# A change to a kernel

A Trainium2 kernel in Tile. Each change is traced through the code before it is run; then its result is given, and at the end why.

## The inputs

From the reference program:

~~~python
D_MODEL = 2048
BATCH = 1
SEQ = 256
DEPTH = 1
HEAD_DIM = 128
SB_HEADS = D_MODEL // (2 * HEAD_DIM)
RET_HEADS = D_MODEL // (2 * HEAD_DIM)
SB_WIDTH = SB_HEADS * HEAD_DIM
RET_WIDTH = RET_HEADS * HEAD_DIM
MIX_WIDTH = SB_WIDTH + RET_WIDTH
IN_WIDTH = 4 * SB_WIDTH + 4 * RET_WIDTH
Q_BLOCK = 128
RET_CHUNK = 128
ROPE_BASE = 10000.0
EPS = 1e-6
DEPTH_2 = 2
N_MEM = 256
SC_WIDTH = 1024
SC_KERNEL = 3
SSD_HEADS = 32
SSD_HEAD_DIM = 64
SSD_WIDTH = SSD_HEADS * SSD_HEAD_DIM
SSD_STATE = 128
SSD_GROUPS = 4
SSD_CONV = 4
SSD_CHUNK = 128
SSD_CONV_DIM = SSD_WIDTH + 2 * SSD_GROUPS * SSD_STATE
DT_MIN = 0.001
DT_MAX = 0.1
MLA_HEADS = 16
MLA_Q_RANK = 768
MLA_KV_RANK = 512
MLA_NOPE = 128
MLA_ROPE = 64
MLA_V = 128
MLA_WIDTH = MLA_HEADS * MLA_V
ROPE_THETA = 10000.0
MEM_HEADS = 4
MEM_HEAD_DIM = 128
MEM_WIDTH = MEM_HEADS * MEM_HEAD_DIM
EVEN_SPLITS = (SC_WIDTH, SC_WIDTH, SC_WIDTH, SC_WIDTH,
               SSD_WIDTH, SSD_CONV_DIM, SSD_HEADS, MEM_WIDTH, MEM_WIDTH)
def setup_inputs(seed=0):
    out = dict(first_inputs(seed))
    for name, value in second_inputs(seed + 1).items():
        if name != "x":
            out[name + "_2"] = value
    return out
def setup_inputs(seed=0):
    import zlib
    import numpy as np
    out = dict(_drawn_inputs(seed))
    spreads = {}
    factors = {'norm_gain': 3.391,
     'sb_q_gain': 8.0,
     'sb_k_gain': 8.0,
     'ret_norm_gain': 7.405,
     'mem_norm_w_2': 8.0,
     'ssd_conv_b_2': 7.192,
     'mem_k0_2': 4.096,
     'mem_v0_2': 3.28,
     'norm1_w_2': 6.436,
     'mla_q_norm_w_2': 8.0,
     'mla_kv_norm_w_2': 8.0,
     'mem_k1_2': 3.47,
     'mem_v1_2': 2.791}
    for name, (base, spread) in spreads.items():
        noise = np.random.default_rng([zlib.crc32(name.encode()), seed]).standard_normal(out[name].shape)
        drawn = base * np.exp(spread * noise) if base else spread * noise
        out[name] = __import__('jax').numpy.asarray(drawn.astype(out[name].dtype))
    for name, factor in factors.items():
        out[name] = (out[name] * factor).astype(out[name].dtype)
    return out
~~~

## The kernel

This version passes the check below. Parts that the changes do not touch are left out, as marked.

~~~python
import math
from collections import deque
from contextlib import ExitStack
import numpy as np
import concourse.bass as bass
import concourse.tile as tile
from concourse import mybir
from concourse._compat import with_exitstack
F32 = mybir.dt.float32
F32R = mybir.dt.float32r
BF16 = mybir.dt.bfloat16
I32 = mybir.dt.int32
AF = mybir.ActivationFunctionType
ALU = mybir.AluOpType
AX = mybir.AxisListType
PSUM = bass.MemoryType.PSUM
P = 128
S = 256
D = 2048
KD = D // P
EPS = 1e-6
NEG = -1e30
LOGEXP = "natural_log_exp_and_others"
SILU = "silu_and_others"
C_ID, C_ONE, C_U, C_TRI, C_ROT, C_NEGS, C_NEGC, C_NEGQ, C_RC, C_RS, C_ID2, C_INV = (
    0, 128, 256, 384, 512, 640, 768, 896, 1024, 1152, 1408, 1440)
C_W = 1441
# ... lines 28 to 61 left out
PARAMS = [
# ... lines 63 to 68 left out
def body(ctx, tc, a, out, dbg=None):
    nc = tc.nc
    PE, ACT, DVE, POOL, SP = nc.tensor, nc.scalar, nc.vector, nc.gpsimd, nc.sync
    cst = ctx.enter_context(tc.tile_pool(name="cst", bufs=1))
    rpool = ctx.enter_context(tc.tile_pool(name="r", bufs=6))
    wpool = ctx.enter_context(tc.tile_pool(name="w", bufs=5))
    apool = ctx.enter_context(tc.tile_pool(name="a", bufs=98))
    bpool = ctx.enter_context(tc.tile_pool(name="b", bufs=16))
    tpool = ctx.enter_context(tc.tile_pool(name="t", bufs=12))
    pjp = ctx.enter_context(tc.tile_pool(name="pj", bufs=4, space=PSUM))
    msp = ctx.enter_context(tc.tile_pool(name="ms", bufs=4, space=PSUM))
    ctx.enter_context(tc.manual_schedule())
    uid = [0]
    def nm(s):
        uid[0] += 1
        return f"{s}_{uid[0]}"
    def A(dt=F32, cols=S):
        return apool.tile([P, cols], dt, tag="A", name=nm("A"))
    def B(shape=(P, 512), dt=F32):
        return bpool.tile(list(shape), dt, tag="B", name=nm("B"))
    def T(n=8):
        return tpool.tile([P, n], F32, tag="T", name=nm("T"))
    def PJ():
        return pjp.tile([P, 512], F32, tag="pj", name=nm("pj"))
    def MS():
        return msp.tile([P, 512], F32, tag="ms", name=nm("ms"))
    def R():
        return rpool.tile([P, 1024], F32, tag="wr", name=nm("wr"))
    def W(kind):
        return wpool.tile([P, 1024], F32R, tag=kind, name=nm(kind))
    def f32(x):
        return x.bitcast(F32)
    def debug(name, ap):
        if dbg is not None and name in dbg:
            nc.scalar.dma_start(dbg[name], ap)
    K = cst.tile([P, C_W], F32, name="K")
    ACT.dma_start(K, a["k_consts"])
    ident = K[:, C_ID:C_ID + P]
    ones = K[:, C_ONE:C_ONE + P]
# ... lines 108 to 113 left out
    prm = cst.tile([P, nparam], F32, name="prm")
    pcol = {}
    c0 = 0
    for name, n in PARAMS:
        pcol[name] = c0
# ... lines 119 to 129 left out
        pr = B((P, P))
# ... lines 131 to 135 left out
    def pv(name, j):
        return prm[:, pcol[name] + j:pcol[name] + j + 1]
    identb = cst.tile([P, P], BF16, name="identb")
    DVE.tensor_copy(identb, ident)
    negb = cst.tile([P, 3, P], BF16, name="negb")
    DVE.tensor_copy(negb, K[:, C_NEGS:C_NEGS + 3 * P].rearrange("p (a b) -> p a b", a=3))
    NEGS, NEGC, NEGQ = (negb[:, j, :] for j in range(3))
    id2 = cst.tile([64, 32], F32R, name="id2")
    DVE.tensor_copy(id2, K[0:64, C_ID2:C_ID2 + 32])
    for g, pr in prows:
        n = g[-1][1] + g[-1][2]
        ps = MS()
        PE.transpose(ps[:, 0:n], pr[0:n], ident[0:n, 0:n])
        b0 = pcol[g[0][0]]
        DVE.tensor_copy(prm[:, b0:b0 + n], ps[:, 0:n])
    table = [None]
    def act(out, in_, func, **kw):
        need = {AF.Exp: LOGEXP, AF.Ln: LOGEXP, AF.Silu: SILU, AF.Sin: SILU}.get(func)
        if need is not None and table[0] != need:
            ACT.preload_act_table_set(need)
            table[0] = need
        ACT.activation(out, in_, func, **kw)
    side = []
    clock = [0]
    def spawn(gen, delay=0):
        side.append([clock[0] + 1 + delay, gen])
    def advance(e):
        try:
            d = next(e[1])
        except StopIteration:
            side.remove(e)
            return
        e[0] = clock[0] + (2 if d is None else d)
    def step():
        clock[0] += 1
        late = sum(1 for e in side if e[0] <= clock[0])
        for _ in range(2 if late > 3 else 1):
            for e in side:
                if e[0] <= clock[0]:
                    advance(e)
                    break
    def force():
        assert side
        advance(min(side, key=lambda e: e[0]))
    def drain():
        while side:
            force()
    def need(lst, i):
        v = lst[i]
        while v is None:
            force()
            v = lst[i]
        return v
    class Lazy:
        def __init__(self, n):
            self.v, self.make, self.n = [None] * n, None, 0
        def __getitem__(self, i):
            while self.n <= min(i + 2, len(self.v) - 1):
                m = min(2, len(self.v) - self.n)
                self.v[self.n:self.n + m] = self.make(range(self.n, self.n + m))
                self.n += m
            return self.v[i]
    class Chunk:
        def __init__(self, src, k0, nk, c0, nc_):
            self.src, self.k0, self.nk, self.c0, self.nc = src, k0, nk, c0, nc_
            self.raw = None
        def dma(self):
            if self.raw is None:
                n = self.nk * self.nc
                self.raw = R()[:, 0:n].rearrange("p (k c) -> p k c", k=self.nk)
                SP.dma_start(
                    self.raw,
                    self.src[self.k0 * P:(self.k0 + self.nk) * P, self.c0:self.c0 + self.nc]
                    .rearrange("(k p) c -> p k c", p=P),
                )
            return self.raw
    class Part:
        weight = 1
        def __init__(self, chunk, k0, n, perm, fn):
            self.chunk, self.k0, self.n, self.perm, self.fn = chunk, k0, n, perm, fn
            self.hi = None
        def load(self):
            if self.hi is not None:
                return
            ch, n = self.chunk, self.n
            o = self.k0 - ch.k0
            raw = ch.dma()[:, o:o + n]
            m, views = (ch.nc, [(lambda x: x, lambda x: x)]) if self.perm is None else self.perm
            hi = W("wh")[:, 0:n * m].rearrange("p (k c) -> p k c", k=n)
            lo = W("wl")[:, 0:n * m].rearrange("p (k c) -> p k c", k=n)
            for fi, fo in views:
                ACT.copy(fo(hi), fi(raw))
            for fi, fo in views:
                DVE.tensor_sub(fo(lo), fi(raw), fo(f32(hi)))
            self.hi, self.lo = hi, lo
        def compute(self):
            self.fn(self)
            self.hi = self.lo = False
    class Do:
        weight = 0
        def __init__(self, fn):
            self.fn = fn
        def load(self):
            pass
        def compute(self):
            self.fn()
    LOOK = 3
    def run(parts):
        for i, p in enumerate(parts):
            seen = 0
            for q in parts[i:]:
                q.load()
                seen += q.weight
                if seen > LOOK:
                    break
            p.compute()
            if isinstance(p, Part):
                step()
    prog = []
    def product(src, kts, c0, ncols, x, begin, mms, evac, perm=None):
        m = ncols if perm is None else perm[0]
        cmax = min(1024 // ncols, 4) if ncols > 64 else 16
        pmax = min(1024 // m, cmax)
        if cmax % pmax:
# ... lines 260 to 262 left out
        i = 0
        while i < len(kts):
            n = 1
            while n < cmax and i + n < len(kts) and kts[i + n] == kts[i] + n:
                n += 1
            ch = Chunk(src, kts[i], n, c0, ncols)
            for j in range(0, n, pmax):
                pn = min(pmax, n - j)
                def fn(part, i0=i + j, pn=pn):
                    if i0 == 0:
                        st["s"] = begin()
                    xs = [need(x, part.k0 + k) for k in range(pn)]
                    mms(st["s"], part, xs, i0 == 0, i0 + pn == len(kts))
                    if i0 + pn == len(kts):
                        evac(st["s"])
                parts.append(Part(ch, kts[i] + j, pn, perm, fn))
            i += n
        return parts
    def fm_mm(o, part, k, c, xs, start, stop):
        xh, xl = xs[k]
        wh, wl = part.hi[:, k, c:c + P], part.lo[:, k, c:c + P]
        PE.matmul(o, wh, xh, start=start, stop=False)
        PE.matmul(o, wh, xl, start=False, stop=False)
        PE.matmul(o, wl, xh, start=False, stop=stop)
    def tm_mm(o, part, k, t, cv, xs, start, stop):
        xh, xl = (v[:, t * P:t * P + P] for v in xs[k])
        wh, wl = cv(part.hi[:, k]), cv(part.lo[:, k])
        PE.matmul(o, xh, wh, start=start, stop=False)
        PE.matmul(o, xh, wl, start=False, stop=False)
        PE.matmul(o, xl, wh, start=False, stop=stop)
    def fm_jobs(src, kts, c0, ncols, x, evac, perm=None):
        nf = (ncols if perm is None else perm[0]) // P
        def begin():
            return [PJ() for _ in range((nf + 1) // 2)]
        def tile_of(ps, f):
            return ps[f // 2][:, (f % 2) * S:(f % 2) * S + S]
        def mms(ps, part, xs, first, last):
            n = len(xs)
            seq = [(f, k) for f in range(nf) for k in range(n)] if last else [
                (f, k) for k in range(n) for f in range(nf)]
            for f, k in seq:
                fm_mm(tile_of(ps, f), part, k, f * P, xs, first and k == 0 and f % 2 == 0,
                      last and k == n - 1 and (f % 2 == 1 or f == nf - 1))
        def fin(ps):
            evac([tile_of(ps, f) for f in range(nf)])
        return product(src, list(kts), c0, ncols, x, begin, mms, fin, perm)
    def tm_jobs(src, kts, c0, ncols, x, evac):
        one = 2 * ncols <= 512
        def begin():
            return [PJ()] if one else [PJ(), PJ()]
        def tile_of(ps, t):
            return ps[0][:, t * ncols:(t + 1) * ncols] if one else ps[t][:, 0:ncols]
        def mms(ps, part, xs, first, last):
            n = len(xs)
            for k in range(n):
                for t in range(2):
                    tm_mm(tile_of(ps, t), part, k, t, lambda w: w, xs,
                          first and k == 0 and not (one and t),
                          last and k == n - 1 and not (one and not t))
        def fin(ps):
            evac([tile_of(ps, t) for t in range(2)])
        return product(src, list(kts), c0, ncols, x, begin, mms, fin)
    KS = range(KD)
    def split(*srcs):
        r = [(A(F32R), A(F32R)) for _ in srcs]
        for (hi, lo), x in zip(r, srcs):
            ACT.copy(hi, x)
        for (hi, lo), x in zip(r, srcs):
            DVE.tensor_sub(lo, x, f32(hi))
        return r
    def split_scaled(xs, gains):
        r = [(A(F32R), A(F32R)) for _ in xs]
        for (hi, lo), x, g in zip(r, xs, gains):
            ACT.activation(hi, x, AF.Copy, scale=g)
        for (hi, lo), x, g in zip(r, xs, gains):
            DVE.scalar_tensor_tensor(lo, x, g, f32(hi), ALU.mult, ALU.subtract)
        return r
    def times(pss, row):
        r = []
        for ps in pss:
            t = A()
            DVE.tensor_tensor(t, ps, row, ALU.mult)
            r.append(t)
        return r
    def copies(pss):
        r = []
        for i, ps in enumerate(pss):
            t = A()
            (DVE.tensor_copy if i % 2 else ACT.copy)(t, ps)
            r.append(t)
        return r
    def rstd_of(ss, n, scale):
        v, y, t = T(n), T(n), T(n)
        DVE.tensor_scalar(v, ss, scale, EPS, ALU.mult, ALU.add)
        act(y, v, AF.Ln)
        act(y, y, AF.Exp, scale=-0.5)
        DVE.tensor_mul(t, v, y)
        DVE.tensor_mul(t, t, y)
        DVE.tensor_scalar(t, t, -0.5, 1.5, ALU.mult, ALU.add)
        DVE.tensor_mul(y, y, t)
        return y
    def ssq_add(ss, sq, first, last):
        for t in range(2):
            PE.matmul(ss[:, t:t + 1], sq[:, t * P:t * P + P], ones[:, 0:1],
                      start=first and t == 0, stop=last and t == 1)
    def bcast_rows(r):
        ps = MS()
        for t in range(2):
            PE.matmul(ps[:, t * P:t * P + P], r[:, t:t + 1].to_broadcast([P, P]), ident,
                      start=True, stop=True)
        return ps[:, 0:S]
    def square(x):
        sq = A()
        ACT.activation(sq, x, AF.Square)
        return sq
    def norm_rows(ss, n):
        return bcast_rows(rstd_of(ss[:, 0:2], 2, 1.0 / n))
    def norm_both(ss, n, rows, cols):
        r = rstd_of(ss[:, 0:2], 2, 1.0 / n)
        DVE.tensor_copy(cols, r)
        yield 1
        DVE.tensor_copy(rows, bcast_rows(r))
    def load_T(src):
        tiles = [A() for _ in range(KD)]
        for c in range(4):
            raws = []
            for t in range(2):
                raw = B()
                SP.dma_start(raw, src[t * P:t * P + P, c * 512:c * 512 + 512])
                raws.append(raw)
            for f in range(0, 4, 2):
                ps = MS()
                for j in range(2):
                    for t in range(2):
                        PE.transpose(ps[:, j * S + t * P:j * S + t * P + P],
                                     raws[t][:, (f + j) * P:(f + j) * P + P], ident)
                for j in range(2):
                    (ACT.copy if j else DVE.tensor_copy)(tiles[4 * c + f + j], ps[:, j * S:j * S + S])
        return tiles
    mem_x, h_x = Lazy(KD), Lazy(KD)
    xT = [None] * KD
    rmem, cmem = A(), cst.tile([P, 2], F32, name="cmem")
    def do_mem():
        memT = load_T(a["mem_2"].rearrange("b s d -> (b s) d"))
        mem_x.make = lambda fs: split_scaled([memT[f] for f in fs], [pv("mem_norm_w_2", f) for f in fs])
        spawn(norm_mem(memT))
    def norm_mem(memT):
        ss = MS()
        for f in range(0, KD, 4):
            sqs = [square(memT[f + i]) for i in range(4)]
            yield 1
            for i in range(4):
                ssq_add(ss, sqs[i], f + i == 0, f + i == KD - 1)
        yield from norm_both(ss, D, rmem, cmem)
    xn = [None] * KD
    def do_x():
        xT[:] = load_T(a["x"].rearrange("b s d -> (b s) d"))
        spawn(norm_x())
    def norm_x():
        ss = MS()
        for f in range(0, KD, 4):
            sqs = [square(xT[f + i]) for i in range(4)]
            yield 1
            for i in range(4):
                ssq_add(ss, sqs[i], f + i == 0, f + i == KD - 1)
        r = rstd_of(ss[:, 0:2], 2, 1.0 / D)
        yield 1
        rb = bcast_rows(r)
        for f in range(0, KD, 4):
            xn[f:f + 4] = times(xT[f:f + 4], rb)
            yield 1
    cs = cst.tile([P, KD], F32, name="cs")
    act(cs, prm[:, pcol["c"]:pcol["c"] + KD], AF.Silu)
    w_ada = a["w_ada"].rearrange("l k c -> (l k) c")
    mod = cst.tile([P, 48], F32, name="mod")
    class Ada:
        def __init__(self, c0, alloc, w):
            self.c0, self.alloc, self.w = c0, alloc, w
        def load(self, k):
            raw = R()
            SP.dma_start(raw, w_ada[k * P:k * P + P, self.c0:self.c0 + 1024])
            raw2 = R()
            SP.dma_start(raw2, w_ada[k * P:k * P + P, self.c0 + 1024:self.c0 + 2048])
            return raw, raw2
        def add(self, k, raw):
            n = 2048 // self.w
            if k == 0:
                self.acc = [self.alloc() for _ in range(n)]
            for j in range(n):
                r = raw[j * self.w // 1024][:, j * self.w % 1024:j * self.w % 1024 + self.w]
                if k == 0:
                    DVE.tensor_scalar(self.acc[j], r, cs[:, 0:1], None, ALU.mult)
                else:
                    DVE.scalar_tensor_tensor(self.acc[j], r, cs[:, k:k + 1], self.acc[j],
                                             ALU.mult, ALU.add)
        def finish(self):
            ps = MS()
            for j in range(16):
                c = j * P
                PE.matmul(ps[:, j:j + 1], self.acc[c // self.w][:, c % self.w:c % self.w + P],
                          ones[:, 0:1], start=True, stop=True)
            f0 = self.c0 // P
            b0 = pcol["b_ada"] + f0
            DVE.tensor_tensor(mod[:, f0:f0 + 16], ps[:, 0:16], prm[:, b0:b0 + 16], ALU.add)
    class AdaRow:
        weight = 2
        def __init__(self, ad, k):
            self.ad, self.k, self.raw = ad, k, None
        def load(self):
            if self.raw is None:
                self.raw = self.ad.load(self.k)
        def compute(self):
            self.ad.add(self.k, self.raw)
    ada = [Ada(0, B, 512), Ada(2048, B, 512)]
    kmem = [[None] * 4 for _ in range(2)]
    vmem = [[None] * 2 for _ in range(2)]
    def mem_k_evac(l):
        def evac(pss):
            kmem[l][:] = times(pss, rmem)
        return evac
    def mem_v_evac(l):
        def evac(pss):
            for t in range(2):
                v = B()
                ACT.activation(v, pss[t], AF.Copy, scale=cmem[:, t:t + 1])
                vmem[l][t] = v
        return evac
    mem_jobs = []
    for l, (wk, wv) in enumerate((("mem_k0_2", "mem_v0_2"), ("mem_k1_2", "mem_v1_2"))):
        mem_jobs += fm_jobs(a[wk], KS, 0, 512, mem_x, mem_k_evac(l))
        mem_jobs += tm_jobs(a[wv], KS, 0, 512, mem_x, mem_v_evac(l))
    amul = cst.tile([P, KD], F32, name="amul")
    def do_mod():
        for ad in ada:
            ad.finish()
        DVE.scalar_tensor_tensor(amul, mod[:, 16:32], 1.0,
                                 prm[:, pcol["norm_gain"]:pcol["norm_gain"] + KD], ALU.add, ALU.mult)
        def make(fs):
            ts = []
            for f in fs:
                t = A()
                DVE.tensor_scalar(t, need(xn, f), amul[:, f:f + 1], mod[:, f:f + 1], ALU.mult, ALU.add)
                ts.append(t)
            return split(*ts)
        h_x.make = make
    prog.append(Do(do_mem))
    rows = [AdaRow(ad, k) for k in range(KD) for ad in ada]
    m = 4
    prog += mem_jobs[:m]
    prog.append(Do(do_x))
    while rows:
        prog += rows[:4]
        rows = rows[4:]
        prog += mem_jobs[m:m + 3]
        m += 3
    prog.append(Do(do_mod))
    prog += mem_jobs[m:]
    w_in = a["w_in"].rearrange("l k c -> (l k) c")
    w_out = a["w_out"].rearrange("l k c -> (l k) c")
    isd = float(1.0 / np.sqrt(128.0))
    gq = cst.tile([P, 2], F32, name="gq")
    DVE.tensor_scalar(gq[:, 0:1], pv("sb_q_gain", 0), isd, None, ALU.mult)
    q_sb, k_sb, v_sb, q_r, k_r, v_r = ([None, None] for _ in range(6))
    o_sb = [None] * 8
    o_r = [None] * 8
    cat = [None] * 16
    def qk_norm_evac(dst, g):
        def evac(ps):
            ss = T(8)
            for t in range(2):
                sq = B()
                ACT.activation(sq, ps[t], AF.Square)
                DVE.tensor_reduce(ss[:, t * 4:t * 4 + 4], sq.rearrange("p (h d) -> p h d", h=4),
                                  AX.X, ALU.add)
            r = rstd_of(ss, 8, 1.0 / 128)
            o = []
            for t in range(2):
                q = B()
                DVE.tensor_tensor(q.rearrange("p (h d) -> p h d", h=4),
                                  ps[t].rearrange("p (h d) -> p h d", h=4),
                                  r[:, t * 4:t * 4 + 4].unsqueeze(2).to_broadcast([P, 4, P]), ALU.mult)
                o.append(q)
            dst[g] = o
        return evac
    def copy_evac(dst, g, then=None):
        def evac(ps):
            o = []
            for t in range(2):
                v = B()
                ACT.copy(v, ps[t])
                o.append(v)
            dst[g] = o
            if then is not None:
                then()
        return evac
    def rot_evac(dst, g):
        def evac(ps):
            o = []
            for t in range(2):
                m, n = B(), B()
                ACT.copy(m, ps[t])
                x4 = m.rearrange("p (h e d) -> p h e d", h=4, e=2)
                n4 = n.rearrange("p (h e d) -> p h e d", h=4, e=2)
                for e in range(2):
                    DVE.tensor_tensor(n4[:, :, e], x4[:, :, 1 - e],
                                      rs[:, t, e].unsqueeze(1).to_broadcast([P, 4, 64]), ALU.mult)
                m8 = m.rearrange("p (h d) -> p h d", h=8)
                POOL.tensor_tensor(m8, m8, rc[:, t].unsqueeze(1).to_broadcast([P, 8, 64]), ALU.mult)
                POOL.tensor_tensor(m, m, n, ALU.add)
                o.append(m)
            dst[g] = o
        return evac
    def qk_T(q, k, h):
        ps = MS()
        c = (h % 4) * P
        for t in range(2):
            PE.transpose(ps[:, t * P:t * P + P], q[h // 4][t][:, c:c + P], ident)
            PE.transpose(ps[:, S + t * P:S + t * P + P], k[h // 4][t][:, c:c + P], ident)
        return ps
    def kq(ps, kT, qT, mask):
        PE.matmul(ps[:, 0:S], kT[:, 0:P], qT, start=True, stop=False)
        PE.matmul(ps[:, S:S + P], kT[:, P:S], qT[:, P:S], start=False, stop=mask is None)
        if mask is not None:
            PE.matmul(ps[:, 0:P], identb, mask, start=False, stop=False)
            PE.matmul(ps[:, S:S + P], identb, mask, start=False, stop=True)
    def vT_w(ps, v, c, w, n=P):
        PE.matmul(ps[:, 0:S], v[0][:, c:c + n], w[:, 0:S], start=True, stop=False)
        PE.matmul(ps[:, P:S], v[1][:, c:c + n], w[:, S:S + P], start=False, stop=True)
    def sb_head(h):
        ps = qk_T(q_sb, k_sb, h)
        qT, kT = A(), A()
        ACT.activation(qT, ps[:, 0:S], AF.Copy, scale=gq[:, 0:1])
        DVE.tensor_scalar(kT, ps[:, S:2 * S], pv("sb_k_gain", 0), None, ALU.mult)
        yield
# ... lines 597 to 599 left out
        ACT.activation(L, z, AF.Abs)
        act(L, L, AF.Exp, scale=-1.0)
        act(L, L, AF.Ln, bias=1.0)
        DVE.scalar_tensor_tensor(Pm, z, 0.0, L, ALU.max, ALU.add)
        DVE.scalar_tensor_tensor(G, z, 0.0, L, ALU.min, ALU.subtract)
        yield
        cps = MS()[:, 0:384]
        PE.matmul(cps, upper, Pm, start=True, stop=False)
        PE.matmul(cps[:, P:S], ones, Pm[:, S:S + P], start=False, stop=True)
        DVE.tensor_tensor(G, G, cps, ALU.subtract)
        act(G, G, AF.Exp)
        yield
        ps = MS()
        vT_w(ps, v_sb[h // 4], (h % 4) * P, G)
        o = A()
        ACT.copy(o, ps[:, 0:S])
        o_sb[h] = o
    def ret_head(h):
        ps = qk_T(q_r, k_r, h)
# ... lines 619 to 621 left out
        dec = B((P, 384))
        SP.dma_start(dec, a["k_decay"][h])
        yield
        z = MS()[:, 0:384]
        kq(z, kT, qT, None)
        M = B((P, 384))
        DVE.tensor_tensor(M, z, dec, ALU.mult)
        yield
        ps = MS()[:, 0:S].rearrange("p (t d) -> p t d", t=2)
        c = (h % 4) * P
        v = v_r[h // 4]
        PE.matmul(ps[:, 0], M[:, 0:P], v[0][:, c:c + P], start=True, stop=True)
        PE.matmul(ps[:, 1], M[:, P:S], v[0][:, c:c + P], start=True, stop=False)
        PE.matmul(ps[:, 1], M[:, S:S + P], v[1][:, c:c + P], start=False, stop=True)
        mu = T(2)
        DVE.tensor_reduce(mu, ps, AX.X, ALU.add)
        DVE.tensor_scalar(mu, mu, 1.0 / 128, None, ALU.mult)
        oc, sq = A(), A()
        oc3 = oc.rearrange("p (t d) -> p t d", t=2)
        DVE.tensor_tensor(oc3, ps, mu.unsqueeze(2).to_broadcast([P, 2, P]), ALU.subtract)
        ACT.activation(sq, oc, AF.Square)
        ss = T(2)
        DVE.tensor_reduce(ss, sq.rearrange("p (t d) -> p t d", t=2), AX.X, ALU.add)
        r = rstd_of(ss, 2, 1.0 / 128)
        DVE.tensor_tensor(oc3, oc3, r.unsqueeze(2).to_broadcast([P, 2, P]), ALU.mult)
        yield
        ps = MS()
        for t in range(2):
            PE.transpose(ps[:, t * P:t * P + P], oc[:, t * P:t * P + P], ident)
        o = A()
        DVE.tensor_scalar(o, ps[:, 0:S], pv("ret_norm_gain", h), None, ALU.mult)
        o_r[h] = o
    def silu_all(pss, row=None):
        if row is not None:
            pss = gs = times(pss, row)
        else:
            gs = [A() for _ in pss]
        for g, ps in zip(gs, pss):
            act(g, ps, AF.Silu)
        return gs
    def gate_evac(osrc, base, dst, off, l=None):
        def evac(pss):
            gs = silu_all(pss, None if l is None else rrow[l])
            def later():
                for f, g in enumerate(gs):
                    DVE.tensor_tensor(g, g, need(osrc, base + f), ALU.mult)
                dst[off + base:off + base + 4] = split(*gs)
                osrc[base:base + 4] = [False] * 4
                yield
            spawn(later())
        return evac
    def gate_side():
        ad = Ada(4096, A, 256)
        for k in range(KD):
            raw = ad.load(k)
            yield 2
            ad.add(k, raw)
            yield 4
        ad.finish()
    def start_heads(fn, g):
        def go():
            for h in range(4 * g, 4 * g + 4):
                spawn(fn(h))
        return go
    jobs = []
    for g in range(2):
        jobs += tm_jobs(w_in, KS, g * 512, 512, h_x, qk_norm_evac(q_sb, g))
        jobs += tm_jobs(w_in, KS, 1024 + g * 512, 512, h_x, qk_norm_evac(k_sb, g))
        jobs += tm_jobs(w_in, KS, 2048 + g * 512, 512, h_x, copy_evac(v_sb, g, start_heads(sb_head, g)))
    for g in range(2):
        jobs += tm_jobs(w_in, KS, 4096 + g * 512, 512, h_x, rot_evac(q_r, g))
        jobs += tm_jobs(w_in, KS, 5120 + g * 512, 512, h_x, rot_evac(k_r, g))
        jobs += tm_jobs(w_in, KS, 6144 + g * 512, 512, h_x, copy_evac(v_r, g, start_heads(ret_head, g)))
    prog.append(Do(lambda: spawn(gate_side())))
    prog += jobs
    jobs = []
    for g in range(2):
        jobs += fm_jobs(w_in, KS, 3072 + g * 512, 512, h_x, gate_evac(o_sb, 4 * g, cat, 0))
    for g in range(2):
        jobs += fm_jobs(w_in, KS, 7168 + g * 512, 512, h_x, gate_evac(o_r, 4 * g, cat, 8))
    prog += jobs
    def resid_evac(g, xs, ss, gate=None):
        def evac(pss):
            for f, ps in enumerate(pss):
                ff = 4 * g + f
                if gate is None:
                    DVE.tensor_tensor(xs[ff], ps, xs[ff], ALU.add)
                else:
                    DVE.scalar_tensor_tensor(xs[ff], ps, gate(ff), xs[ff], ALU.mult, ALU.add)
            if ss is None:
                return
            sqs = [square(xs[4 * g + f]) for f in range(4)]
            if g < 3:
                if g == 0:
                    ss[1] = sqs[0]
                for sq in sqs[1 if g == 0 else 0:]:
                    POOL.tensor_tensor(ss[1], ss[1], sq, ALU.add)
            else:
                drain()
                ss[0] = MS()
                for f, sq in enumerate([ss[1]] + sqs):
                    ssq_add(ss[0], sq, f == 0, f == 4)
        return evac
    def gain_tiles(x, xs, wname):
        x.make = lambda fs: split_scaled([xs[f] for f in fs], [pv(wname, f) for f in fs])
    def want(name):
        if table[0] != name:
            ACT.preload_act_table_set(name)
            table[0] = name
    def dump(name):
        if dbg is not None and name in dbg:
            for f in range(16):
                ACT.dma_start(dbg[name][f], xT[f])
    ss = [None, None]
    prog.append(Do(lambda: want(LOGEXP)))
    for g in range(4):
        prog += fm_jobs(w_out, KS, g * 512, 512, cat,
                        resid_evac(g, xT, ss, gate=lambda ff: mod[:, 32 + ff:33 + ff]))
    h0 = Lazy(KD)
    def at_x1():
        dump("x1")
        gain_tiles(h0, xT, "norm0_w_2")
        spawn(rows_of(0, ss))
    rrow = [A(), A()]
    rcol = cst.tile([P, 2, 2], F32, name="rcol")
    def rows_of(l, ss):
        yield from norm_both(ss[0], D, rrow[l], rcol[:, l])
    prog.append(Do(at_x1))
    def mem_head(l, h, mq, dst):
        q = mq[h]
        mq[h] = False
        ps = MS().rearrange("p (t k) -> p t k", t=2)
        for t in range(2):
            PE.matmul(ps[:, t], q[:, t * P:t * P + P], kmem[l][h], start=True, stop=True)
        p = softmax([ps[:, 0], ps[:, 1]], isd)
        yield
        ps = MS()
# ... lines 759 to 765 left out
        ps = MS()
# ... lines 767 to 771 left out
        dst[h] = o
    def softmax(rows, scale):
        m, sm = T(4), T(4)
        n = len(rows)
        p = B()
        for i, r in enumerate(rows):
            DVE.reduce_max(m[:, i:i + 1], r, AX.X)
        DVE.tensor_scalar(m[:, 0:n], m[:, 0:n], -scale, None, ALU.mult)
        o = 0
        pr = []
        for i, r in enumerate(rows):
            w = r.shape[-1]
            pr.append(p[:, o:o + w])
            act(pr[-1], r, AF.Exp, scale=scale, bias=m[:, i:i + 1])
            o += w
        for i in range(n):
            DVE.tensor_reduce(sm[:, i:i + 1], pr[i], AX.X, ALU.add)
        DVE.reciprocal(sm[:, 0:n], sm[:, 0:n])
        for i in range(n):
            DVE.tensor_scalar(pr[i], pr[i], sm[:, i:i + 1], None, ALU.mult)
        return p
    def copy_f(dst, base):
        def evac(pss):
            dst[base:base + 4] = times(pss, rrow[0])
        return evac
    NSC = 8
    w0 = a["w_in0_2"]
    dtb = cst.tile([P, 32], F32, name="dtb")
    SP.dma_start(dtb, a["ssd_dt_bias_2"].partition_broadcast(P))
    alog = cst.tile([P, 32], F32, name="alog")
    SP.dma_start(alog, a["ssd_a_log_2"].partition_broadcast(P))
    dsk = cst.tile([P, 16], F32, name="dsk")
    for i in range(2):
        SP.dma_start(
            dsk[64 * i:64 * i + 64],
            a["ssd_d_2"].rearrange("(j i) -> i j", i=2)[i].partition_broadcast(64),
            allow_slow_non_contiguous=True)
    dt = cst.tile([P, 2, 32], F32, name="dt")
    negA = cst.tile([P, 2, 32], F32, name="negA")
    arow = cst.tile([64, 384], F32R, name="arow")
    CB = [None] * 4
    xs = [None] * 16
    ys = [None] * 16
    Bt, Ct = [None] * 4, [None] * 4
    def dt_evac(ps):
# ... lines 817 to 820 left out
        act(e, z, AF.Abs)
        act(e, e, AF.Exp, scale=-1.0)
        DVE.tensor_scalar(s_, e, 2.0, None, ALU.add)
        DVE.reciprocal(s_, s_)
# ... lines 825 to 830 left out
        DVE.tensor_scalar(p, p, 2.0, None, ALU.mult)
        DVE.scalar_tensor_tensor(z, z, 0.0, p, ALU.max, ALU.add)
        ea = T(32)
        act(ea, alog, AF.Exp)
# ... lines 835 to 840 left out
    def cum(dta):
        ps = MS()
        PE.matmul(ps[0:64, 0:P], dta[0], tri, start=True, stop=False)
        PE.matmul(ps[0:64, P:S], dta[0], ones, start=False, stop=False)
        PE.matmul(ps[0:64, P:S], dta[1], tri, start=False, stop=True)
        hi = A(F32R)
        ACT.copy(hi[0:64], ps[0:64, 0:S])
# ... lines 848 to 851 left out
        ps = MS()
        PE.matmul(ps[:, 0:32], tri, dta[0][:, 0:32], start=True, stop=False)
        PE.matmul(ps[:, 32:64], ones, dta[0][:, 0:32], start=False, stop=False)
        PE.matmul(ps[:, 32:64], tri, dta[1][:, 0:32], start=False, stop=True)
        DVE.tensor_scalar(negA.rearrange("p t h -> p (t h)"), ps[:, 0:64], -1.0, None, ALU.mult)
        yield
    def conv(u, wname, taps, nf, j):
        o = A()
        DVE.tensor_scalar(o, u[:, taps - 1:taps - 1 + S], pv(wname, (taps - 1) * nf + j), None, ALU.mult)
        for i in range(taps - 1):
            DVE.scalar_tensor_tensor(o, u[:, i:i + S], pv(wname, i * nf + j), o, ALU.mult, ALU.add)
        return o
    def padded(n):
        u = B((P, S + n))
        POOL.memset(u[:, 0:n], 0.0)
        return u, u[:, n:n + S]
    def xbc_evac(dst, base, j0, then=None):
        def evac(pss):
            us = []
            for f, ps in enumerate(pss):
                u, d = padded(3)
                DVE.tensor_tensor(d, ps, rrow[0], ALU.mult)
                us.append(u)
            def later():
                os = []
                for f in range(4):
                    os.append(conv(us[f], "ssd_conv_w_2", 4, 24, j0 + f))
                    yield 1
                for f, o in enumerate(os):
                    act(o, o, AF.Silu, bias=pv("ssd_conv_b_2", j0 + f))
                    dst[base + f] = o
                if then is not None:
                    then()
            spawn(later())
        return evac
    def cb_gen(g):
        ps = MS()[:, 0:384]
        kq(ps, need(Bt, g), need(Ct, g), None)
        t = B((P, 384))
        ACT.copy(t, ps)
        CB[g] = t
        Bt[g] = Ct[g] = False
        yield
    def ssd_pair(j):
# ... lines 896 to 905 left out
        E = []
# ... lines 907 to 918 left out
        ps = MS()
# ... lines 920 to 926 left out
    def after_xs(g):
        def go():
            for j in range(4 * g, 4 * g + 4):
                spawn(ssd_pair(j), 1)
        return go
    def after_c():
        for g in range(4):
            spawn(cb_gen(g), 1)
# ... lines 935 to 949 left out
            def later():
                for f in range(4):
                    o = conv(us[f], "sc_conv_w_2", 3, 8, base + f)
                    POOL.tensor_tensor(o, o, rrow[0], ALU.mult)
                    sc[base + f] = o
                    yield 1
            spawn(later())
        return evac
    def scb_evac(base):
        def evac(pss):
            for f, ps in enumerate(pss):
                t = need(sc, base + f)
                DVE.tensor_tensor(t, t, ps, ALU.mult)
        return evac
    def mq_evac(l, mq, o_m):
        def evac(pss):
            mq[:] = times(pss, rrow[l])
            for h in range(4):
                spawn(mem_head(l, h, mq, o_m), 1)
        return evac
    def z_evac(g):
        def evac(pss):
            gs = silu_all(pss, rrow[0])
            for f, t in enumerate(gs):
                y = need(ys, 4 * g + f)
                DVE.tensor_tensor(y, y, t, ALU.mult)
            spawn(ssd_norm(g))
        return evac
# ... lines 978 to 989 left out
        rb = bcast_rows(r)
# ... lines 991 to 995 left out
    jobs = []
# ... lines 997 to 999 left out
    def dtq_evac(half):
        def evac(pss):
            for t in range(2):
                c, o = (32, 0) if half == 0 else (0, 240)
                ACT.activation(mqt[t][:, o:o + 272 - c], pss[t][:, c:272], AF.Copy,
                               scale=rcol[:, 0, t:t + 1])
            if half == 0:
                dt_evac([p[:, 0:32] for p in pss])
            else:
                for h in range(4):
                    spawn(mq_head(h), 1)
        return evac
    def mq_head(h):
        ps = MS()
        for t in range(2):
            PE.transpose(ps[:, t * P:t * P + P], mqt[t][:, h * P:h * P + P], ident)
        mq[h], = copies([ps[:, 0:S]])
        yield
        yield from mem_head(0, h, mq, o_m)
# ... lines 1019 to 1030 left out
    class Cat:
        def __init__(self, parts):
            self.parts = parts
        def __getitem__(self, i):
            for p in self.parts:
                if i < len(p):
                    return p[i]
                i -= len(p)
# ... lines 1039 to 1050 left out
    def at_x2():
        dump("x2")
        gain_tiles(h1, xT, "norm1_w_2")
        spawn(rows_of(1, ss2))
        spawn(rope_tables(), 8)
# ... lines 1056 to 1094 left out
    class Off:
        def __init__(self, lst, o):
            self.lst, self.o = lst, o
        def __getitem__(self, i):
            return self.lst[self.o + i]
        def __setitem__(self, i, v):
            self.lst[self.o + i] = v
    def zc_evac(base):
        def evac(pss):
            zc[base:base + 4] = silu_all(pss, rrow[1])
        return evac
    def c_evac(dst, ssb, base, n):
        def evac(pss):
            m = len(pss)
            dst[base:base + m] = times(pss, rrow[1])
            sqs = [square(x) for x in dst[base:base + m]]
            if base == 0:
                ssb[0] = MS()
            def later():
                for i, sq in enumerate(sqs):
                    ssq_add(ssb[0], sq, base + i == 0, base + i == n - 1)
                yield
            spawn(later(), 1)
        return evac
    def rope(x):
        ps = MS()[:, 0:S]
        PE.matmul(ps, rotm, x, start=True, stop=True)
        t = A()
        DVE.tensor_tensor(t, ps, rt['s'], ALU.mult)
        DVE.tensor_tensor(x, x, rt['c'], ALU.mult)
        POOL.tensor_tensor(x, x, t, ALU.add)
        return x
    def kr_evac(pss):
        t, = times(pss, rrow[1])
        def go():
            kr[0] = rope(t)
            yield
        spawn(go(), 1)
    dup = (P, [(lambda x: x, lambda x: x[:, :, 0:64]), (lambda x: x, lambda x: x[:, :, 64:128])])
    jobs = []
# ... lines 1135 to 1146 left out
    rkv, rq, ckvc = A(), A(), cst.tile([P, 2], F32, name="ckvc")
    rqc = cst.tile([P, 2], F32, name="rqc")
    def c_rows():
        yield from norm_both(sskv[0], 512, rkv, ckvc)
        yield from norm_both(ssq[0], 768, rq, rqc)
# ... lines 1152 to 1155 left out
    scale = float(192 ** -0.5)
    qn, qr, kn, vv = [None] * 16, [None] * 8, [None] * 16, [None] * 8
    def mla_jobs(p):
        w_uq, w_ukv = a["mla_w_uq_2"], a["mla_w_ukv_2"]
        def begin_kv():
            return [PJ(), PJ()]
        def mms_kv(ps, part, xs, first, last):
            for k in range(len(xs)):
                f0, l0 = first and k == 0, last and k == len(xs) - 1
                for i in range(2):
                    fm_mm(ps[0][:, i * S:i * S + S], part, k, 256 * i, xs, f0 and i == 0, l0 and i == 1)
                for t in range(2):
                    tm_mm(ps[1][:, t * S:t * S + S].rearrange("p (h d) -> p h d", h=2), part, k, t,
                          lambda w: w.rearrange("p (h e) -> p h e", h=2)[:, :, P:S], xs,
                          f0 and t == 0, l0 and t == 1)
        def evac_kv(ps):
            kn[2 * p:2 * p + 2] = times([ps[0][:, i * S:i * S + S] for i in range(2)], rkv)
            v = B()
            for t in range(2):
                ACT.activation(v[:, t * S:t * S + S], ps[1][:, t * S:t * S + S], AF.Copy,
                               scale=ckvc[:, t:t + 1])
            vv[p] = v.rearrange("p (t c) -> p t c", t=2)
        def evac_q(pss):
            qn[2 * p], qn[2 * p + 1], qr[p] = times(pss, rq)
            spawn(mla_pair(p), 1)
# ... lines 1181 to 1221 left out
    jobs = []
# ... lines 1223 to 1227 left out
    ssf = cst.tile([P, 2, 4], F32, name="ssf")
    def x2_gen(g):
        for t in range(2):
            ps = MS()
            for f in range(4):
                PE.transpose(ps[:, f * P:f * P + P], xT[4 * g + f][:, t * P:t * P + P], ident)
            b = B()
            ACT.copy(b, ps)
            x2[t][g] = b
        b = B()
        SP.dma_start(b, a["final_norm_w_2"][g * 512:g * 512 + 512].partition_broadcast(P))
        fw[g] = b
        yield
    def out_evac(g):
        def evac(ps):
            for t in range(2):
                x = need(x2[t], g)
                DVE.tensor_tensor(x, x, ps[t], ALU.add)
                sq = B()
                ACT.activation(sq, x, AF.Square)
                DVE.tensor_reduce(ssf[:, t, g:g + 1], sq, AX.X, ALU.add)
                POOL.tensor_tensor(x, x, fw[g], ALU.mult)
                x3[t][g] = x
            if g < 3:
                spawn(x2_gen(g + 1))
# ... lines 1253 to 1270 left out
_INS = ["x", "c", "w_ada", "b_ada", "norm_gain", "w_in", "sb_q_gain", "sb_k_gain", "ret_norm_gain",
# ... lines 1272 to 1276 left out
def kernel(**inputs):
# ... lines 1278 to 1283 left out
    for name, arr in arrays.items():
        args[name] = nc.dram_tensor(f"in_{name}_dram", arr.shape, mybir.dt.from_np(arr.dtype),
                                    kind="ExternalInput").ap()
    out = nc.dram_tensor("out_0_dram", (1, S, D), F32, kind="ExternalOutput").ap()
# ... lines 1288 to 1292 left out
~~~

## The check

Each version is built for the chip and then run in the instruction-level simulator with its race detector on. The run must end, and the outputs must be finite and agree with the reference within bounds. A version can fail by a data race, a semaphore race, a deadlock, NaN or inf, wrong values, a read of memory that it has not written, or a refusal by the build. The simulator fills memory that was never written with NaN and refuses most reads of bytes that still belong to an earlier tile. Tile gives a tile its slot at its first write; tiles of one tag take their slots in the order in which the code first writes them, while other ready work may be reordered; a deadlock over slots is found when the kernel is built.

## Change 1, to the kernel above

~~~diff
--- before.py
+++ after.py
@@ -399,7 +399,7 @@
                 for j in range(2):
                     (ACT.copy if j else DVE.tensor_copy)(tiles[4 * c + f + j], ps[:, j * S:j * S + S])
         return tiles
-    mem_x, h_x = Lazy(KD), Lazy(KD)
+    mem_x = Lazy(KD)
     xT = [None] * KD
     rmem, cmem = A(), cst.tile([P, 2], F32, name="cmem")
     def do_mem():
@@ -414,7 +414,7 @@
             for i in range(4):
                 ssq_add(ss, sqs[i], f + i == 0, f + i == KD - 1)
         yield from norm_both(ss, D, rmem, cmem)
-    xn = [None] * KD
+    rx = A()
     def do_x():
         xT[:] = load_T(a["x"].rearrange("b s d -> (b s) d"))
         spawn(norm_x())
@@ -427,53 +427,64 @@
                 ssq_add(ss, sqs[i], f + i == 0, f + i == KD - 1)
         r = rstd_of(ss[:, 0:2], 2, 1.0 / D)
         yield 1
-        rb = bcast_rows(r)
-        for f in range(0, KD, 4):
-            xn[f:f + 4] = times(xT[f:f + 4], rb)
-            yield 1
+        DVE.tensor_copy(rx, bcast_rows(r))
+        xready[0] = True
+    xready = [None]
     cs = cst.tile([P, KD], F32, name="cs")
     act(cs, prm[:, pcol["c"]:pcol["c"] + KD], AF.Silu)
     w_ada = a["w_ada"].rearrange("l k c -> (l k) c")
     mod = cst.tile([P, 48], F32, name="mod")
+    gain = prm[:, pcol["norm_gain"]:pcol["norm_gain"] + KD]
+    amul = cst.tile([P, KD], F32, name="amul")
     class Ada:
-        def __init__(self, c0, alloc, w):
-            self.c0, self.alloc, self.w = c0, alloc, w
-        def load(self, k):
-            raw = R()
-            SP.dma_start(raw, w_ada[k * P:k * P + P, self.c0:self.c0 + 1024])
-            raw2 = R()
-            SP.dma_start(raw2, w_ada[k * P:k * P + P, self.c0 + 1024:self.c0 + 2048])
-            return raw, raw2
-        def add(self, k, raw):
-            n = 2048 // self.w
-            if k == 0:
-                self.acc = [self.alloc() for _ in range(n)]
+        def __init__(self, cols, w, alloc):
+            self.cols, self.w, self.alloc = cols, w, alloc
+            self.acc, self.ps = [None] * len(cols), None
+        def load(self, i, k, n):
+            raw = R()[:, 0:n * self.w].rearrange("p (k c) -> p k c", k=n)
+            c0 = self.cols[i]
+            SP.dma_start(raw, w_ada[k * P:(k + n) * P, c0:c0 + self.w].rearrange("(k p) c -> p k c", p=P))
+            return raw
+        def mm(self, i, w, v):
+            first = self.ps is None
+            if first:
+                self.ps = MS()
+            nb = self.w // P
+            for b in range(nb):
+                PE.matmul(self.ps[:, i * nb + b:i * nb + b + 1], w[:, b * P:b * P + P], v,
+                          start=first and b == 0, stop=False, skip_group_check=True)
+        def on_pe(self, i, raw, k, n):
             for j in range(n):
-                r = raw[j * self.w // 1024][:, j * self.w % 1024:j * self.w % 1024 + self.w]
-                if k == 0:
-                    DVE.tensor_scalar(self.acc[j], r, cs[:, 0:1], None, ALU.mult)
+                self.mm(i, raw[:, j], cs[:, k + j:k + j + 1])
+        def on_dve(self, i, raw, k, n):
+            for j in range(n):
+                s = cs[:, k + j:k + j + 1]
+                if self.acc[i] is None:
+                    self.acc[i] = self.alloc()
+                    DVE.tensor_scalar(self.acc[i], raw[:, j], s, None, ALU.mult)
                 else:
-                    DVE.scalar_tensor_tensor(self.acc[j], r, cs[:, k:k + 1], self.acc[j],
-                                             ALU.mult, ALU.add)
+                    DVE.scalar_tensor_tensor(self.acc[i], raw[:, j], s, self.acc[i], ALU.mult, ALU.add)
         def finish(self):
-            ps = MS()
-            for j in range(16):
-                c = j * P
-                PE.matmul(ps[:, j:j + 1], self.acc[c // self.w][:, c % self.w:c % self.w + P],
-                          ones[:, 0:1], start=True, stop=True)
-            f0 = self.c0 // P
-            b0 = pcol["b_ada"] + f0
-            DVE.tensor_tensor(mod[:, f0:f0 + 16], ps[:, 0:16], prm[:, b0:b0 + 16], ALU.add)
-    class AdaRow:
-        weight = 2
-        def __init__(self, ad, k):
-            self.ad, self.k, self.raw = ad, k, None
+            nb = self.w // P
+            for i, t in enumerate(self.acc):
+                if t is not None:
+                    self.mm(i, t, ones[:, 0:1])
+            for i, c0 in enumerate(self.cols):
+                f0 = c0 // P
+                b0 = pcol["b_ada"] + f0
+                DVE.tensor_tensor(mod[:, f0:f0 + nb], self.ps[:, i * nb:(i + 1) * nb],
+                                  prm[:, b0:b0 + nb], ALU.add)
+            self.acc = self.ps = None
+    class AdaUnit:
+        weight = 1
+        def __init__(self, ad, i, k, n, pe):
+            self.ad, self.i, self.k, self.n, self.pe, self.raw = ad, i, k, n, pe, None
         def load(self):
             if self.raw is None:
-                self.raw = self.ad.load(self.k)
+                self.raw = self.ad.load(self.i, self.k, self.n)
         def compute(self):
-            self.ad.add(self.k, self.raw)
-    ada = [Ada(0, B, 512), Ada(2048, B, 512)]
+            (self.ad.on_pe if self.pe else self.ad.on_dve)(self.i, self.raw, self.k, self.n)
+            self.raw = False
     kmem = [[None] * 4 for _ in range(2)]
     vmem = [[None] * 2 for _ in range(2)]
     def mem_k_evac(l):
@@ -491,32 +502,6 @@
     for l, (wk, wv) in enumerate((("mem_k0_2", "mem_v0_2"), ("mem_k1_2", "mem_v1_2"))):
         mem_jobs += fm_jobs(a[wk], KS, 0, 512, mem_x, mem_k_evac(l))
         mem_jobs += tm_jobs(a[wv], KS, 0, 512, mem_x, mem_v_evac(l))
-    amul = cst.tile([P, KD], F32, name="amul")
-    def do_mod():
-        for ad in ada:
-            ad.finish()
-        DVE.scalar_tensor_tensor(amul, mod[:, 16:32], 1.0,
-                                 prm[:, pcol["norm_gain"]:pcol["norm_gain"] + KD], ALU.add, ALU.mult)
-        def make(fs):
-            ts = []
-            for f in fs:
-                t = A()
-                DVE.tensor_scalar(t, need(xn, f), amul[:, f:f + 1], mod[:, f:f + 1], ALU.mult, ALU.add)
-                ts.append(t)
-            return split(*ts)
-        h_x.make = make
-    prog.append(Do(do_mem))
-    rows = [AdaRow(ad, k) for k in range(KD) for ad in ada]
-    m = 4
-    prog += mem_jobs[:m]
-    prog.append(Do(do_x))
-    while rows:
-        prog += rows[:4]
-        rows = rows[4:]
-        prog += mem_jobs[m:m + 3]
-        m += 3
-    prog.append(Do(do_mod))
-    prog += mem_jobs[m:]
     w_in = a["w_in"].rearrange("l k c -> (l k) c")
     w_out = a["w_out"].rearrange("l k c -> (l k) c")
     isd = float(1.0 / np.sqrt(128.0))
@@ -671,23 +656,87 @@
             spawn(later())
         return evac
     def gate_side():
-        ad = Ada(4096, A, 256)
-        for k in range(KD):
-            raw = ad.load(k)
-            yield 2
-            ad.add(k, raw)
-            yield 4
-        ad.finish()
+        for i in range(4):
+            ad = Ada([4096 + 512 * i], 512, B)
+            for k in range(0, KD, 2):
+                raw = ad.load(0, k, 2)
+                yield 1
+                ad.on_dve(0, raw, k, 2)
+                yield 2
+            ad.finish()
     def start_heads(fn, g):
         def go():
             for h in range(4 * g, 4 * g + 4):
                 spawn(fn(h))
         return go
+    hT = [None] * KD
+    h_x = hT
+    class Pair:
+        def __init__(self, p):
+            self.p = p
+            self.ad = Ada([2048 + 256 * p, 256 * p], 256, A)
+        def finish(self):
+            p = self.p
+            fs = (2 * p, 2 * p + 1)
+            need(xready, 0)
+            ts = times([xT[f] for f in fs], rx)
+            self.ad.finish()
+            DVE.scalar_tensor_tensor(amul[:, 2 * p:2 * p + 2], mod[:, 16 + 2 * p:18 + 2 * p], 1.0,
+                                     gain[:, 2 * p:2 * p + 2], ALU.add, ALU.mult)
+            for t, f in zip(ts, fs):
+                ACT.activation(t, t, AF.Identity, scale=amul[:, f:f + 1], bias=mod[:, f:f + 1])
+            hT[2 * p:2 * p + 2] = split(*ts)
+    NG = 3
+    kst = [None] * NG
+    kevac = [qk_norm_evac(q_sb, 0), qk_norm_evac(k_sb, 0), copy_evac(v_sb, 0, start_heads(sb_head, 0))]
+    def k_part(p, g):
+        def fn(part):
+            if p == 0:
+                kst[g] = [PJ(), PJ()] if g < 2 else [MS(), MS()]
+            xs = [hT[part.k0 + k] for k in range(2)]
+            for k in range(2):
+                for t in range(2):
+                    tm_mm(kst[g][t], part, k, t, lambda w: w, xs, p == 0 and k == 0, p == 7 and k == 1)
+            if p == 7:
+                kevac[g](kst[g])
+        return Part(Chunk(w_in, 2 * p, 2, g * 1024, 512), 2 * p, 2, None, fn)
+    pairs = [Pair(p) for p in range(8)]
+    units = []
+    for pr in pairs:
+        u = [AdaUnit(pr.ad, i, k, 4, i == 0) for k in range(0, KD, 4) for i in range(2)]
+        units.append(u)
+    prog.append(Do(do_mem))
+    prog += mem_jobs[:4]
+    mem_jobs = mem_jobs[4:]
+    prog.append(Do(do_x))
+    back = 0.0
+    ready = []
+    wait = 0
+    p = 0
+    queue = [u for us in units for u in us]
+    nu = 0
+    while queue or ready or mem_jobs:
+        if (back < 3.0 or not queue) and (mem_jobs or ready):
+            prog.append(mem_jobs.pop(0) if mem_jobs else ready.pop(0))
+            back += 2.66 - 1.45
+        elif queue:
+            u = queue.pop(0)
+            prog.append(u)
+            back = max(back + (0.86 if u.pe else 0.0) - 1.45, 0.0)
+            nu += 1
+            if nu % 8 == 2 and nu > 8:
+                prog.append(Do(pairs[p].finish))
+            if nu % 8 == 4 and nu > 8:
+                ready += [k_part(p, g) for g in range(NG)]
+                p += 1
+        if not queue and p < 8:
+            prog.append(Do(pairs[p].finish))
+            ready += [k_part(p, g) for g in range(NG)]
+            p += 1
     jobs = []
-    for g in range(2):
-        jobs += tm_jobs(w_in, KS, g * 512, 512, h_x, qk_norm_evac(q_sb, g))
-        jobs += tm_jobs(w_in, KS, 1024 + g * 512, 512, h_x, qk_norm_evac(k_sb, g))
-        jobs += tm_jobs(w_in, KS, 2048 + g * 512, 512, h_x, copy_evac(v_sb, g, start_heads(sb_head, g)))
+    jobs += tm_jobs(w_in, KS, 512, 512, h_x, qk_norm_evac(q_sb, 1))
+    jobs += tm_jobs(w_in, KS, 1536, 512, h_x, qk_norm_evac(k_sb, 1))
+    jobs += tm_jobs(w_in, KS, 2560, 512, h_x, copy_evac(v_sb, 1, start_heads(sb_head, 1)))
     for g in range(2):
         jobs += tm_jobs(w_in, KS, 4096 + g * 512, 512, h_x, rot_evac(q_r, g))
         jobs += tm_jobs(w_in, KS, 5120 + g * 512, 512, h_x, rot_evac(k_r, g))
~~~

### Trace

1. The hunks in order.
 - `h_x` stops being a `Lazy`; `xn` becomes one row `rx = A()` and a flag `xready`.
 - `Ada` is rewritten: raws in tag "wr" (6 slots), PSUM columns in tag "ms" (4 banks), optional accumulators. `AdaUnit` replaces `AdaRow`, weight 1.
 - `do_mod` and the old program order go.
 - `gate_side` runs four 512-wide passes, accumulator from `B` (16 slots) instead of eight from `A`, with yields 1 and 2 instead of 2 and 4.
 - `Pair`, `k_part`, `kst` (four "pj", two "ms") and a new planner interleave units, mem jobs and the first q/k/v group. The remaining group-1 jobs follow.

2. Planner. Units of pair p are numbers 8p+1 to 8p+8. `nu % 8 == 2 and nu > 8` places `finish` of pair 0 at nu=10, pair 1 at 18, pair 6 at 58. `nu % 8 == 4` readies the parts at 12, 20, up to 60. At nu=64 the queue is empty with p=7, so pair 7 is finished and its parts added. Every `k_part(p, g)` follows `finish` of p, so `hT[part.k0 + k]` is filled. Closed.

3. Are four "pj" banks in `kst` compatible with mem jobs? `mem_jobs.pop(0) if mem_jobs else ready.pop(0)` issues every mem part before any k part. Closed.

4. "ms": `kst[2]` holds two. Pair p+1's first PE unit takes a bank before pair p finishes, so four are held from unit 8p+9 to the finish. Only k parts or units can lie between, and the side norms have ended by that stage. `finish` takes no new bank. After the last pair only the two remain, and `copy_evac` reads them before the heads, which first run in the following `step()`. Closed.

5. Accumulation on one bank. `start=first and b == 0` clears the bank's bits once. The other columns find clear bits and overwrite, then add. The Trainium skill's PSUM page states this: one `first_mm` clears the bank over the written quadrants, and a write without it overwrites where the bit is clear. Columns i*2+b match `self.ps[:, i * nb:(i + 1) * nb]`. The DVE accumulators fold k within partitions and `ones` sums them. Values close.

6. "wr" and W. `LOOK = 3` loads four weights' worth: at most four wide raws against 6 slots and four W pairs against 5. A raw is 4*256 = 1024 or 2*512 = 1024 columns, so it fits. "A": mem_x 32, hT 32, xT 16, kmem 8, and rmem, rx, ts and acc about 6, total 94 of 98 even when all overlap; the mem tiles are mostly gone by then. Closed.

7. Tag "B" and side timing. Number the `step()` after `k_part(7,2)` as s1. Heads 0-3 are due; late=4, so h0 and h1 advance. `gate_side` is spawned after them, due s2. h2 advances at s2, s4, s6, s8; h0 and h1 at s1, s3, s5, s7. An `sb_head` takes four advances by its printed yields. h3 advances at s9, 11, 13, 15. Gate advances at s10, 12, 14, 16, then every 1 and 2 steps: 18, 19, 21, 22, 24, 25. Each job has 8 parts (1024//512 = 2 k tiles per part), so q1 evacuates before s9, k1 before s17 and v1 before s25. At q1: vmem 4 + group 0's 6 + sq 2 + q 2 = 14. Fits.

8. Next group: the gate now stands first in `side`, and `for e in side` takes the first due entry.
 - s25: gate, h4. s26: h5. s27: gate, h4. s28: gate, h5. s29: h4. s30: gate, h5. s31: gate, h4 (ends). s32: h5 (ends).
 - At the q_r0 evacuation, before s33: vmem 4, group 1's 6, gate accumulator 1, and m, n twice 4 = 15. Fits.
 - s33, s34: late=3, gate alone. s35: h6 first advance. s36, s37: gate; the 17th gate advance (s36) finishes pass 0 and the 18th writes pass 1's accumulator. s38: h6 second advance. s39, s40: gate again, though h6 is due at 40.
 - The k_r0 evacuation comes before s41, with h6 between its second and third advance and h7 not started.

9. Which "B" tiles are held there? `v = B()` in `mem_v_evac` gives 4, read only by later `mem_head`. q, k and v of group 1 give 6, which h7 still reads. q_r0 gives 2 and the gate accumulator 1. h6 holds `Pm` and `G`. Their allocation line in `sb_head` is left out; they are 384 columns wide (`Pm[:, S:S + P]`, `cps` 0:384), wider than the 256-column `A`, and `ret_head` uses `B((P, 384))` for that shape. On that reading the total is 4+6+2+1+2 = 15.

10. `rot_evac` then wants m0, n0, m1, n1. m0 takes slot 16. n0 is written by DVE and must wait for a release. Is that fatal? `Pm`'s last readers are the PE matmuls of h6's third advance (s41). PE can reach them without DVE's n0, so `Pm` frees and n0 proceeds. The first wait is not a cycle.

11. m1 takes n0's slot after `POOL.tensor_tensor(m, m, n, ALU.add)`. Held are 4+6+2+1, `G`, m0 and m1 = 16. n1, a DVE write, needs a seventeenth.
 - `G` frees only after `DVE.tensor_tensor(G, G, cps, ALU.subtract)`, the Exp and the PE `vT_w`; that subtract stands behind n1 in DVE's order.
 - The accumulator needs DVE too.
 - q1 and k1 free at h7's transposes, which come after h6's `vT_w` on PE (h6's fourth advance at s44, h7 later), and that needs `G`.
 - vmem, q_r0 and m0, m1 have still later readers.
 Every candidate lies behind n1, with the order fixed by `tc.manual_schedule()`. This is a cycle over slots.

12. Did the old pacing avoid it? The old gate yielded 2 and 4 and took its accumulators from `A`, so heads got more steps and "B" carried one tile less. The new pair of edits makes the count 17.

13. Other new operands: `AF.Identity` with [P,1] scale and bias on ACT, fp32 matmul of `raw` by a `cs` column, and `rx` written by DVE before `xready[0] = True`, which `finish` needs. `need(xready, 0)` forces the side queue if required. All close.

14. Weighing: values, PSUM flags, raws and the planner hold. The fault met is slot exhaustion of tag "B" in the k_r0 `rot_evac`, fixed by issue order and not by timing. The one soft point is the left-out allocation of `L, Pm, G`. The forecast is a deadlock over slots, found at build.

Verdict before the run: it deadlocks (chance of passing: 17 in 100).

### Result

The version deadlocked.

~~~text
DeadlockException: Deadlock detected!
Tile wr_757_3685 (needed by I-3686, InstDMACopy from kernel.py::206) is waiting for a slot of tag 'wr' of pool 'r' (bufs=6); all of that tag's slots are held by wr_739_3600, wr_744_3620, wr_745_3622, wr_748_3642, wr_753_3665, wr_756_3683.
Tile B_737_3589 (needed by I-3591, InstTensorTensor from kernel.py::552) is waiting for a slot of tag 'B' of pool 'b' (bufs=16); all of that tag's slots are held by B_235_1066, B_236_1068, B_328_1658, B_329_1660, B_564_2788, B_565_2790, B_611_2996, B_612_2998, B_642_3156, B_643_3158, B_692_3380, B_694_3387, B_716_3489, B_723_3517, B_734_3581, B_736_3588.
If the tiles on a line above must be live at the same time, raise bufs= for their tag or give some of them another tag.
  line 1337, in kernel: with tile.TileContext(nc) as tc:
~~~

## Trying a fix

Step 11 found it. `B_737_3589` is n1 of k_r0's `rot_evac`; one of `B_716_3489` and `B_723_3517` is the gate accumulator and the other likely `G`. The wr line names tiles made after n1, a consequence. One "B" holder must go; `A` has room.

~~~diff
--- before.py
+++ after.py
@@ -657,10 +657,10 @@
         return evac
     def gate_side():
-        for i in range(4):
-            ad = Ada([4096 + 512 * i], 512, B)
-            for k in range(0, KD, 2):
-                raw = ad.load(0, k, 2)
+        for i in range(8):
+            ad = Ada([4096 + 256 * i], 256, A)
+            for k in range(0, KD, 4):
+                raw = ad.load(0, k, 4)
                 yield 1
-                ad.on_dve(0, raw, k, 2)
+                ad.on_dve(0, raw, k, 4)
                 yield 2
             ad.finish()
~~~

Without the accumulator n1 takes slot 16 and h6 can go on. Eight passes of four loads keep 32 raws of 1024 columns and the same yields, so the gate ends at s108, before w_out's first evacuation ahead of s113. "A" peaks near 94 of 98; the last `rot_evac` call reaches 16 with n0 freed by POOL. The risks are left-out lines and a hidden later fault. Chance of passing: 82 in 100.

The patched version passed the check.

The run confirms that one "B" tile fewer is enough; the patched version was not run on a chip. The patch cures the fault for the check and leaves the gate's 32 loads at the same yields. It gives up the four 512-wide passes for eight of 256, with twice as many DVE multiply-adds and finishes. Raising `bufs=16` of pool "b" is untested, and would need room from another pool. The forecast's peak for "A" was not measured.

## Why change 1 failed

The deciding rule is a slot count against in-order issue: a tile whose release depends, directly or through another engine, on an instruction behind the waiting write in its engine's order cannot supply the slot. `G` is last read on PE, but that read needs the DVE subtract that stands behind n1. It comes from the code under `tc.manual_schedule()` and from the message. Before the change `Ada(4096, A, 256)` kept the gate's accumulators out of "B", which left that tag one slot more for the tiles of a `rot_evac` beside a half-finished head.

On a chip. The build stops while the instructions are being ordered, so no program exists and nothing reaches a chip.

The trace in hindsight. Step 11 decided the case, on the counts of steps 7 to 9. Step 6 is not refuted by the "wr" line: the six raws held there were all made after the waiting "B" tile, so they are loads that ran ahead of the stall. Step 9 rested on left-out allocation lines of `sb_head`; the message fits that reading but does not label the tiles. Step 12 blames a pair of edits. The patched version keeps the yields at 1 and 2 and moves the accumulator to `A`, so the faster yields did not have to be undone. The old yields with the accumulator in `B` were not run.

To carry over. When a long-running side generator's accumulator moves to another pool tag, count that tag's live tiles at its busiest evacuation, with the half-finished generators included, and check whether every holder's release depends, directly or through another engine, on work queued behind the waiting write on an in-order engine. One holder whose release does not is enough to end that wait.
